# A change to a kernel

A Trainium2 kernel in raw Bass. Each change is traced through the code before it is run; then its result is given, and at the end why.

## The inputs

From the reference program:

~~~python
D_MODEL = 1024
BATCH = 1
SEQ = 1024
DEPTH = 1
DEC_BATCH = 8
DEC_SEQ = 1
PAST_LEN = 2048
PAGE_SIZE = 128
N_HEADS = 16
HEAD_DIM = 64
N_KV_HEADS = 4
GROUP = N_HEADS // N_KV_HEADS
ATTN_WIDTH = N_HEADS * HEAD_DIM
KV_WIDTH = N_KV_HEADS * HEAD_DIM
WINDOW = 128
ATTN_BLOCK = WINDOW
ATTN_SCALE = HEAD_DIM ** -0.5
NEG_BIG = -1e30
SGU_CHUNK = 128
SGU_WIDTH = D_MODEL
SGU_GROUPS = 8
SGU_GROUP_DIM = SGU_WIDTH // SGU_GROUPS
D_FF = 4 * D_MODEL
EPS = 1e-6
IN_SIZES = (SGU_WIDTH, SGU_WIDTH, ATTN_WIDTH, KV_WIDTH, KV_WIDTH, D_MODEL, D_MODEL)
IN_WIDTH = sum(IN_SIZES)
IN_OFFSETS = tuple(int(o) for o in np.cumsum(IN_SIZES)[:-1])
kernel_name = "hybrid_gated_sgu_swa_decoder_step"
_drawn_inputs = setup_inputs
def setup_inputs(seed: int = 0) -> dict:
    key = jax.random.key(seed)
    ks = jax.random.split(key, 20)
    nrm = lambda k, shape, scale: jax.random.normal(k, shape, jnp.float32) * scale
    gain = lambda k, shape: 1.0 + nrm(k, shape, 0.02)
    cache_shape = (DEPTH, DEC_BATCH, WINDOW, N_KV_HEADS, HEAD_DIM)
    return {
        "x_prompt": nrm(ks[0], (BATCH, SEQ, D_MODEL), 1.0),
        "x_sample": nrm(ks[1], (DEC_BATCH, DEC_SEQ, D_MODEL), 1.0),
        "cache_k_win": nrm(ks[2], cache_shape, 1.0),
        "cache_v_win": nrm(ks[3], cache_shape, 1.0),
        "ln1_g": gain(ks[4], (DEPTH, D_MODEL)),
        "w_in": nrm(ks[5], (DEPTH, D_MODEL, IN_WIDTH), D_MODEL ** -0.5),
        "sgu_norm_g": gain(ks[6], (DEPTH, SGU_WIDTH)),
        "sgu_w": nrm(ks[7], (DEPTH, SGU_GROUPS, SGU_CHUNK, SGU_CHUNK), 0.5 * SGU_CHUNK ** -0.5),
        "sgu_b": 1.0 + nrm(ks[8], (DEPTH, SGU_GROUPS, SGU_CHUNK), 0.1),
        "attn_sinks": nrm(ks[9], (DEPTH, N_HEADS), 1.0),
        "w_oa": nrm(ks[10], (DEPTH, SGU_WIDTH, D_MODEL), SGU_WIDTH ** -0.5),
        "w_ob": nrm(ks[11], (DEPTH, ATTN_WIDTH, D_MODEL), ATTN_WIDTH ** -0.5),
        "w_out": nrm(ks[12], (DEPTH, D_MODEL, D_MODEL), D_MODEL ** -0.5),
        "ln2_g": gain(ks[13], (DEPTH, D_MODEL)),
        "w_up": nrm(ks[14], (DEPTH, D_MODEL, D_FF), D_MODEL ** -0.5),
        "w_down": nrm(ks[15], (DEPTH, D_FF, D_MODEL), D_FF ** -0.5),
        "lnf_g": gain(ks[16], (D_MODEL,)),
    }
def setup_inputs(seed=0):
    import zlib
    import numpy as np
    out = dict(_drawn_inputs(seed))
    spreads = {}
    factors = {'ln1_g': 2.717, 'sgu_norm_g': 19.523, 'ln2_g': 3.099, 'lnf_g': 23.461, 'attn_sinks': 5.943}
    for name, (base, spread) in spreads.items():
        noise = np.random.default_rng([zlib.crc32(name.encode()), seed]).standard_normal(out[name].shape)
        drawn = base * np.exp(spread * noise) if base else spread * noise
        out[name] = __import__('jax').numpy.asarray(drawn.astype(out[name].dtype))
    for name, factor in factors.items():
        out[name] = (out[name] * factor).astype(out[name].dtype)
    return out
~~~

## The kernel

This version passes the check below. Parts that the changes do not touch are left out, as marked.

~~~python
from contextlib import ExitStack
import concourse.bass as bass
from concourse import mybir
from concourse.alu_op_type import AluOpType as ALU
F32 = mybir.dt.float32
F32R = mybir.dt.float32r
ACT = mybir.ActivationFunctionType
ds = bass.ds
class Chain:
    def __init__(self, eng, sem):
        self.eng, self.sem, self.n, self.local, self.outer = eng, sem, 0, 0, []
    def link(self, instruction):
# ... lines 13 to 19 left out
        before, per = self.outer.pop()
        assert self.local == per, self.local
        self.n, self.local = before + turns * per, 0
def build_trunk(nc, x_prompt, x_sample, cache_k, cache_v, ln1_g, w_in, sgu_norm_g, sgu_w, sgu_b,
                sinks, w_oa, w_ob, w_out, ln2_g, w_up, w_down, lnf_g,
                y_prompt, y_sample, k_win_p, v_win_p, k_win_s, v_win_s, sgu_v_s, x_keep, xn_keep, h_keep):
    P = 128
    SEQ, D = x_prompt.shape[1], x_prompt.shape[2]
    NB = x_sample.shape[0]
    T = SEQ + NB
    NT = 3
    TN = T // NT
    KT = D // P
    NBLK = SEQ // P
    NTOK = NBLK + 1
    W, NG, HD = cache_k.shape[2], cache_k.shape[3], cache_k.shape[4]
    H = sinks.shape[1]
# ... lines 37 to 41 left out
    ROWS = [P] * NBLK + [NB]
# ... lines 43 to 57 left out
    with ExitStack() as ctx:
# ... lines 59 to 73 left out
        xn_hi = place("xn_hi", [P, KT, T], F32R, r_0)
        xn_lo = place("xn_lo", [P, KT, T], F32R, r_0b)
# ... lines 76 to 78 left out
        x_stage = place("x_stage", [P, NTOK, D], F32, r_1)
# ... lines 80 to 96 left out
        xg = place("xg", [P, 3, KT, P], F32, r_2 + 4 * D)
# ... lines 98 to 100 left out
        x_t = place("x_t", [P, KT, T], F32, r_3)
# ... lines 102 to 119 left out
        HT = T // 2
        HN = HT // 2
        MH = KT // 2
        MW = MH * P
        wbuf = [place(f"wbuf{n}", [P, MH, MW], F32, at_) for n, at_ in enumerate(
            (r_3 + 8 * MH * HT + 4 * MH * MW + 4 * NB * HPG, r_3 + 8 * MH * HT, r_0b, r_0b + 4 * MH * MW, r_raw))]
        t_0 = place("t_0", [P, MH, HT], F32, r_0b + 8 * MH * MW)
        t_1 = place("t_1", [P, MH, HT], F32, r_0b + 8 * MH * MW + 4 * MH * HT)
        gv_row = place("gv_row", [P, D], F32, r_0b + 8 * MH * MW)
        bb = place("bb", [P, GS, P], F32, r_0b + 8 * MH * MW + 4 * D)
        vn = place("vn", [P, 2, D], F32, r_0b + 8 * MH * MW + 4 * MH * HT)
        wp_hi = place("wp_hi", [P, 2, MH, 2 * P], F32R, r_whi)
        wp_lo = place("wp_lo", [P, 2, MH, 2 * P], F32R, r_wlo)
        ident = sb("ident", [P, P])
        ones = sb("ones", [P, P])
        g1, g2 = sb("g1", [P, KT]), sb("g2", [P, KT])
        ssq, var, rstd = sb("ssq", [P, NTOK]), sb("var", [P, NTOK]), sb("rstd", [P, NTOK])
        mhalf = sb("mhalf", [P, NTOK])
        slopes, nsink = sb("slopes", [P, H]), sb("nsink", [P, H])
# ... lines 139 to 142 left out
        r_dec = region(4 * NB * H + 4 * NG * NB)
        q_dec = place("q_dec", [HD, NB, H], F32, r_dec)
        k_dec, v_dec = place("k_dec", [HD, NG, NB], F32, r_dec + 4 * NB * H), sb("v_dec", [HD, NG, NB])
        wt_dec = place("wt_dec", [NB, GS, NB], F32, r_dec)
        wt00 = place("wt00", [NB, GS], F32, r_dec + 4 * NB * H)
        r_s = region(4 * T + 8 * MH * HT)
# ... lines 149 to 158 left out
        sq_tmp = place("sq_tmp", [P, 2, HT], F32, r_s)
        rstd_b = place("rstd_b", [P, T], F32, r_s)
        xp_hi = [place(f"xp_hi{n}", [P, MH, HT], F32R, at_) for n, at_ in enumerate((r_3, r_s + 4 * T))]
        xp_lo = [place(f"xp_lo{n}", [P, MH, HT], F32R, at_ + 4 * MH * HT) for n, at_ in enumerate((r_3, r_s + 4 * T))]
        tmp = place("tmp", [P, D], F32, r_s + 4 * T)
# ... lines 164 to 169 stand in the diff
            return slice(t * P, t * P + ROWS[t])
        def sem(name):
            return ctx.enter_context(nc.semaphore(name))
        w_loaded = [sem("w_loaded0"), sem("w_loaded1")]
        w_hi_ready, w_split = sem("w_hi_ready"), sem("w_split")
        job_done = sem("job_done")
        bank_done, bank_hi, bank_free, gate_free = sem("bank_done"), sem("bank_hi"), sem("bank_free"), sem("gate_free")
        small_in, g1_in = sem("small_in"), sem("g1_in")
        const_ready = sem("const_ready")
# ... lines 179 to 185 stand in the diff
        scores_ready, scores_masked = sem("scores_ready"), sem("scores_masked")
        exp_done, rden_done, probs_ready, probs_turned = sem("exp_done"), sem("rden_done"), sem("probs_ready"), sem("probs_turned")
        pt_a, pt_v = sem("pt_a"), sem("pt_v")
        pv_done = sem("pv_done")
        o_moved = sem("o_moved")
# ... lines 191 to 200 left out
        xn_kept = [sem(f"xn_kept{n}") for n in range(3)]
# ... lines 202 to 211 left out
        xp_hi_ready, xp_split = sem("xp_hi_ready"), sem("xp_split")
# ... lines 213 to 259 left out
        def quarter(x, kh, th, n):
            return x[:, MH * kh + 2 * n:MH * kh + 2 * n + 2, th * HT:(th + 1) * HT]
# ... lines 262 to 279 left out
        def out_slot(x, i, p):
            mh, th = OUT_AT[i]
            return x[:, MH * mh + p, th * HT:(th + 1) * HT].rearrange("p (b t) -> p b t", b=2)
        def c_half(x, m):
            mh, th = C_ORDER[m // 2]
            return x[:, MH * mh + 2 * (m % 2):MH * mh + 2 * (m % 2) + 2, th * HT:(th + 1) * HT]
# ... lines 286 to 290 left out
        def keep_half(x, m):
            mh, th = C_ORDER[m // 2]
            row = (MH * mh + 2 * (m % 2)) * P
            return x[row:row + 2 * P, th * HT:(th + 1) * HT].rearrange("(k p) t -> p k t", p=P)
        @block.sync
        def _(sp):
# ... lines 297 to 306 stand in the diff
                    sp.dma_start(dst, src).then_inc(w_loaded[s], 16)
# ... lines 308 to 325 stand in the diff
                    sp.dma_start(dst[0, :, 0:W - 1].rearrange("b t g d -> b (t g d)"),
                                 src[0, :, 1:W].rearrange("b t g d -> b (t g d)")).then_inc(win_stored, 16)
            with sp.Fori(0, KT // 2) as i:
                for s in range(2):
                    load_block(i * 2 + JB + s, s, w_in, 0, i * 2 * P + s * P + OGB)
            def load_quarter(g, name):
# ... lines 332 to 334 left out
                row, col = row + kh * MH * P, col + mh * MW
                sp.dma_start(wbuf[roles(g)[name[:2]]][:, :, :],
                             w[row:row + MW, col:col + MW].rearrange("(k p) n -> p k n", p=P)).then_inc(wb_loads(g, name)[0], 16)
            def bring(g, x, kept, quarter_, landed):
                kh, th = quarter_
                if quarter_ == (1, 1):
                    sp.wait_ge(xp_split, 2 * 7 * (g + 1))
# ... lines 342 to 344 left out
                sp.dma_start(x[:, MH * kh:MH * kh + MH, cols],
                             kept[MH * P * kh:MH * P * (kh + 1), cols].rearrange("(k p) t -> p k t", p=P)).then_inc(landed[quarter_], 16)
# ... lines 347 to 352 left out
            sp.wait_ge(job_done, JW + 1)
            load_quarter(0, "21")
            load_quarter(0, "22")
            for g in range(NM):
                for w in range(14):
                    if g == G_OB and w in (9, 10, 11, 12):
                        bring(g, xn, xn_keep, ((1, 0), (0, 0), (0, 1), (1, 1))[w - 9], xn_in)
# ... lines 360 to 368 left out
                    if g == G_U and w == 0:
                        sp.wait_ge(vn_ready, NTOK)
                        sp.dma_start(sgu_v_s[0, :, 0, :], vn[0:NB, NBLK % 2, :]).then_inc(vs_stored, 16)
# ... lines 372 to 389 left out
                    if g == G_V and w == 10:
                        sp.wait_ge(xp_split, 2 * (7 * G_V + 6))
                        sp.dma_start(gv_row[:, :], sgu_norm_g.to_broadcast([P, D])).then_inc(gain_in, 16)
                        sp.dma_start(bb[:, :, :].rearrange("p g t -> p (g t)"),
                                     sgu_b.rearrange("a g t -> a (g t)").to_broadcast([P, GS * P])).then_inc(gain_in, 16)
            sp.wait_ge(xp_split, 2 * 7 * (NM - 1))
            sp.dma_start(gf_row[:, :], lnf_g.rearrange("(a n) -> a n", a=1).to_broadcast([P, D])).then_inc(gf_in, 16)
            for t in range(NTOK):
                sp.wait_ge(y_ready, t + 1)
                dst = y_prompt[0, t * P:(t + 1) * P, :] if t < NBLK else y_sample[:, 0, :]
                sp.dma_start(dst, y_t[0:ROWS[t], t % YS, :]).then_inc(y_stored[t % YS], 16)
            for s in range(YS):
                sp.wait_ge(y_stored[s], 16 * ((NTOK + YS - 1 - s) // YS))
# ... lines 403 to 406 left out
        def _(pool):
            chain = Chain(pool, chain_p)
            pool.sem_inc(w_split, 2)
            pool.sem_inc(job_done, 1)
            pool.sem_inc(bank_free, NT)
# ... lines 412 to 419 left out
            for t in range(NTOK):
                r = ROWS[t]
                pool.wait_ge(sq_done, t + 1)
                chain.link(nc.gpsimd.tensor_scalar(var[0:r, t:t + 1], ssq[0:r, t:t + 1], 1.0 / D, EPS,
                                                   ALU.mult, ALU.add))
                nc.gpsimd.tensor_tensor(rstd[0:r, t:t + 1], var[0:r, t:t + 1], mhalf[0:r, 0:1],
                                        ALU.pow).then_inc(rstd_done, 1)
# ... lines 427 to 432 stand in the diff
                nc.gpsimd.tensor_tensor(xg[:, t % 3, :, 0:r], x_t[:, :, toks(t)],
                                        g1[:, :].unsqueeze(2).to_broadcast([P, KT, r]), ALU.mult).then_inc(xg_done, 1)
            for h in range(H):
                nc.gpsimd.memset(slopes[:, h:h + 1], 2.0 ** (-8.0 * (h + 1) / H))
            nc.gpsimd.memset(ones[:, :], 1.0)
# ... lines 438 to 444 left out
            def unit(u, slot, b):
# ... lines 446 to 448 left out
                nc.gpsimd.tensor_tensor(p, p, rden[:, slot, :].unsqueeze(2).to_broadcast([P, HPG, 2 * P - lo]),
                                        ALU.mult).then_inc(probs_ready, 1)
            pool.wait_ge(nsink_ready, 1)
            def bias(g):
                nc.gpsimd.tensor_copy(nsink_g[:, :], nsink[:, g * HPG:(g + 1) * HPG])
                nc.gpsimd.tensor_tensor(
                    abias[:, :, :], dist8[:, :].unsqueeze(1).to_broadcast([P, HPG, 2 * P]),
                    slopes[:, g * HPG:(g + 1) * HPG].unsqueeze(2).to_broadcast([P, HPG, 2 * P]),
                    ALU.mult).then_inc(abias_ready, 1)
            bias(0)
            for u in range(NU):
                if u % NBLK == NBLK - 1 and u + 1 < NU:
                    pool.wait_ge(scores_masked, u + 1)
                    bias(u // NBLK + 1)
                unit(u, u % 2, u % NBLK)
# ... lines 464 to 539 left out
            for t in range(NTOK):
                r = ROWS[t]
                pool.wait_ge(y_sq, t + 1)
                chain.link(nc.gpsimd.tensor_scalar(var[0:r, t:t + 1], ssq[0:r, t:t + 1], 1.0, EPS, ALU.mult, ALU.add))
# ... lines 544 to 546 left out
        def _(act):
            def copy(dst, src):
                return nc.scalar.activation(dst, src, ACT.Copy)
            def copy_scaled(dst, src, scale):
                return nc.scalar.activation(dst, src, ACT.Copy, scale=scale)
            with nc.allow_non_contiguous_dma(reason="gains to partitions, 4 KB"):
# ... lines 553 to 555 left out
            def w_high(j):
                act.wait_ge(w_loaded[j % 2], j // 2 * 32 + 32)
                if j >= 2:
                    act.wait_ge(job_done, j)
                copy(w_hi[:, j % 2], raw[:, j % 2]).then_inc(w_hi_ready, 1)
            def high(t):
                r = ROWS[t]
# ... lines 563 to 581 stand in the diff
                cols = slice(b * TN, (b + 1) * TN)
                act.wait_ge(*((bank_done, 2 * j + b + 1) if b < 2 else (job_done, j + 2)))
                if j >= JB:
                    copy(gate_b[:, j - JB, cols], ps[:, b, 0:TN]).then_inc(bank_hi if n < NS else gate_free, 1)
                    return
                par, pair = j // 3 % 2, j % 3 - 1
                if pair < 0:
                    copy(kv_t[par][:, cols], ps[:, b, 0:TN])
                    for half in range(2):
                        last = copy(k_hi[par][half * HD:(half + 1) * HD, cols], ps[0:HD, b, 0:TN])
                else:
                    for half in range(2):
                        last = copy(q_st[par][0:HD, 2 * pair + half, cols], ps[half * HD:(half + 1) * HD, b, 0:TN])
                last.then_inc(bank_hi, 1)
            def exps(u):
                slot, lo = u % 2, P if u % NBLK == 0 else 0
# ... lines 598 to 603 left out
            def move_pt(u):
# ... lines 605 to 607 left out
                copy(p_t[:, 1, :, :], ps[:, 4 + 2 * (u % 2), :].rearrange("p (h q) -> p h q", h=HPG)).then_inc(pt_a, 1)
            def out(u):
                g, b = u // NBLK, u % NBLK
                act.wait_ge(pv_done, u + 1)
                copy(b_all[:, 2 * g:2 * g + 2, b * P:(b + 1) * P],
                     ps[:, 7, 0:2 * P].rearrange("p (t q) -> p t q", t=2)).then_inc(o_moved, 1)
            w_high(1)
            for n in range(3 * NT):
                if n == NT:
                    for slot in range(3):
                        act.wait_ge(xn_kept[slot], 3 * 16)
                bank_high(n)
                if n in (2, 5):
                    w_high(n // NT + 2)
            act.wait_ge(x_kept, 16)
# ... lines 623 to 643 left out
            for dst, src in ((ck, cache_k), (cv, cache_v)):
                act.dma_start(dst[:, :, :], src[0].rearrange("b w g d -> w b (g d)")).then_inc(cache_in, 16)
# ... lines 646 to 649 left out
            for b in range(NB):
# ... lines 651 to 653 left out
                copy(ck_t[:, b % 2, :, :], ps[0:HD, 6 + b % 2, :].rearrange("p (g w) -> p g w", g=NG)).then_inc(dk_moved, 1)
# ... lines 655 to 668 left out
            def w_high_piece(h):
                g, i, q = h // 14, h // 2 % 7, h % 2
                act.wait_ge(*((job_done, JW + h) if h < 2 else (prod_done, 2 * (h - 1))))
# ... lines 672 to 677 left out
                copy(wp_hi[:, h % 2], w_source(g, i, q)).then_inc(wp_hi_ready, 1)
            def x_high(n, half):
# ... lines 680 to 699 left out
                copy(xp_hi[n % 2][:, 2 * half:2 * half + 2, :], x_source(g, i, half)).then_inc(xp_hi_ready, 1)
# ... lines 701 to 729 left out
            def square(m):
                th = C_ORDER[m // 2][1]
                act.wait_ge(*c_moved(G_OUT, m))
                if m in (0, 4):
                    dst = sq_acc[:, :, th * HT:(th + 1) * HT]
                    act.wait_ge(xp_split, 2 * (7 * G_OUT + 6) + 1)
                else:
                    dst = sq_tmp[:, :, :]
                    act.wait_ge(sq_added, (1, 2, 3, 5, 6, 7).index(m))
                nc.scalar.activation(dst, c_half(res, m), ACT.Square).then_inc(sq_ready, 1)
            act.wait_ge(db_ready, 1)
            with nc.allow_non_contiguous_dma(reason="one number of each group"):
                act.dma_start(wt00[:, :], sgu_w[0, :, 0, 0:1].rearrange("g s -> s g").to_broadcast([NB, GS])).then_inc(gain_in, 16)
# ... lines 743 to 748 left out
            for h in range(HALVES):
# ... lines 750 to 763 left out
                if g == G_OB and w < KT:
# ... lines 765 to 768 left out
                if g == G_V and w == 13:
                    for t in range(NTOK):
                        r, bank = ROWS[t], 2 * (t % 2)
# ... lines 772 to 776 left out
                        nc.scalar.activation(vn[0:r, t % 2, :].rearrange("p (a b) -> p a b", a=2), ps[0:r, bank:bank + 2, :],
# ... lines 778 to 780 left out
            for t in range(NTOK):
                r, bank = ROWS[t], 2 * (t % 4)
# ... lines 783 to 785 left out
                nc.scalar.activation(y_junk[0:r, :, :], ps[0:r, bank:bank + 2, :], ACT.Square, scale=float(D) ** -0.5,
                                     accum_out=ssq[0:r, t:t + 1]).then_inc(y_sq, 1)
        @block.vector
        def _(dve):
            chain = Chain(dve, chain_v)
            tt, ts, cp = nc.vector.tensor_tensor, nc.vector.tensor_scalar, nc.vector.tensor_copy
# ... lines 792 to 807 stand in the diff
                dve.wait_ge(bank_hi, n + 1)
                if j >= JB:
                    dve.sem_inc(bank_free, 1)
                    return
                par, g, pair = j // 3 % 2, j // 3, j % 3 - 1
                dec = slice(TN - NB, TN)
                for half in range(2):
                    rows = slice(half * HD, (half + 1) * HD)
                    if pair < 0:
                        last = tt(k_lo[par][rows, cols], ps[0:HD, b, 0:TN], k_hi[par][rows, cols].bitcast(F32), ALU.subtract)
                    else:
                        h = 2 * pair + half
                        last = tt(q_st[par][HD:P, h, cols], ps[rows, b, 0:TN], q_st[par][0:HD, h, cols].bitcast(F32), ALU.subtract)
                        if b == NT - 1:
                            last = cp(q_dec[:, :, g * HPG + h], ps[rows, b, dec])
                if pair < 0 and b == NT - 1:
                    cp(k_dec[:, g, :], ps[0:HD, b, dec])
                    last = cp(v_dec[:, g, :], ps[HD:P, b, dec])
                last.then_inc(bank_free, 1)
            def mask(u):
                slot, lo = u % 2, P if u % NBLK == 0 else 0
# ... lines 829 to 831 left out
                if u % NBLK == 0:
                    dve.wait_ge(abias_ready, u // NBLK + 1)
                cp(prob[:, slot, :, 2 * P], nsink_g[:, :])
# ... lines 835 to 844 left out
            def move_pt(u):
# ... lines 846 to 848 left out
                if u % NBLK == 0:
                    dve.sem_inc(pt_v, 1)
                else:
                    cp(p_t[:, 0, :, :], ps[:, 3 + 2 * (u % 2), :].rearrange("p (h q) -> p h q", h=HPG)).then_inc(pt_v, 1)
            def move_v(g, n):
                dve.wait_ge(kv_turned, 3 * g + n + 1)
                if n == 1:
                    if g >= 1:
                        dve.wait_ge(tail_out, 64 * g)
                    cp(kv_tail[:, 0, :], ps[:, 7, 3 * P:4 * P]).then_inc(tail_ready, 1)
# ... lines 859 to 861 left out
            dve.wait_ge(small_in, 32)
            ts(nsink[:, :], nsink[:, :], -1.0, None, ALU.mult).then_inc(nsink_ready, 1)
# ... lines 864 to 867 left out
            for u in range(NU):
# ... lines 869 to 878 left out
                if b == 2:
                    dve.wait_ge(kv_turned, 3 * g + 3)
                    cp(kv_tail[0:NB, 1, :], ps[0:NB, 7, 0:P]).then_inc(tail_ready, 1)
# ... lines 882 to 897 left out
            tt(prod_t[:, :, :].rearrange("p b (g h) -> p b g h", g=NG), q_dec[:, :, :].rearrange("p b (g h) -> p b g h", g=NG),
               k_dec[:, :, :].rearrange("p g b -> p b g").unsqueeze(3).to_broadcast([HD, NB, NG, HPG]),
               ALU.mult).then_inc(dprod_ready, 1)
            split_lo(JB + 5, 1)
            dve.wait_ge(dst_done, NB)
            cp(st_sb[:, :], ps[:, 5, 0:P]).then_inc(dst_moved, 1)
# ... lines 904 to 911 left out
            ts(dself[:, :], ident[:, :], dprob[:, W:W + 1], None, ALU.mult).then_inc(dprobs, 1)
            split_lo(JB + 7, 1)
            dve.wait_ge(dp_turned, 1)
            cp(dp_t[:, :, :].rearrange("p b h -> p (b h)"), ps[:, 3, 0:P]).then_inc(dp_moved, 1)
# ... lines 916 to 927 left out
            def w_low_piece(h):
                g, i, q = h // 14, h // 2 % 7, h % 2
                dve.wait_ge(wp_hi_ready, h + 1)
                tt(wp_lo[:, h % 2], w_source(g, i, q), wp_hi[:, h % 2].bitcast(F32), ALU.subtract).then_inc(wp_split, 1)
            def x_low(n, half):
                two = slice(2 * half, 2 * half + 2)
                dve.wait_ge(xp_hi_ready, 2 * n + half + 1)
                tt(xp_lo[n % 2][:, two, :], x_source(n // 7, n % 7, half), xp_hi[n % 2][:, two, :].bitcast(F32),
                   ALU.subtract).then_inc(xp_split, 1)
            def out_dve(h):
# ... lines 938 to 940 left out
                for p in (2 * (h % 2), 2 * (h % 2) + 1):
# ... lines 942 to 948 left out
                    tt(slot, slot, banks(p), ALU.subtract if minus else ALU.add).then_inc(out_v, 1)
            def finish_up(g, m):
# ... lines 951 to 953 left out
                nc.vector.scalar_tensor_tensor(
                    out=c, in0=c, scalar=0.0, in1=rstd_b[:, th * HT:(th + 1) * HT].unsqueeze(1).to_broadcast([P, 2, HT]),
                    op0=ALU.max, op1=ALU.mult).then_inc(fin_v, 1)
            def finish_a(m):
                dve.wait_ge(*act_done(G_U, m))
                a_ = c_half(mix, m)
                tt(a_, a_, c_half(gate, m), ALU.mult).then_inc(fin_v, 1)
            def finish_ob(m):
                mh, n = C_ORDER[m // 2][0], m % 2
                dve.wait_ge(*c_moved(G_OB, m))
                dve.wait_ge(gate_ready, MH * mh + 2 * n + 2)
                c = c_half(gate, m)
                tt(c, c, c_half(gate_b, m), ALU.mult).then_inc(fin_v, 1)
            def finish_oa(m):
# ... lines 968 to 970 left out
                tt(c, c, c_half(gate, m), ALU.mult).then_inc(fin_v, 1)
            def blocks(g, n):
                return [[quarter(x_of[g], kh, th, n) for th in range(2)] for kh in range(2)]
            def x_sum1(g, n):
                b = blocks(g, n)
                if g == G_OB:
                    dve.wait_ge(job_done, JW + 1)
# ... lines 978 to 980 left out
                elif g == G_U:
                    dve.wait_ge(mix_ready, NTOK)
# ... lines 983 to 986 left out
                tt(x_source(g, 5, n), b[0][0], b[0][1], ALU.subtract).then_inc(t_added, 1)
            def x_sum2(g, n):
# ... lines 989 to 991 left out
                elif g == G_U:
                    dve.wait_ge(vs_stored, 16)
                    dve.wait_ge(mixed, NTOK)
                dve.wait_ge(t_added, t_count(g, 1 + n))
                nc.vector.scalar_tensor_tensor(out=x_source(g, 2, n), in0=b[1][1], scalar=-1.0, in1=x_source(g, 5, n),
                                               op0=ALU.mult, op1=ALU.subtract).then_inc(t_added, 1)
            def x_sum3(g, n):
                b = blocks(g, n)
                tt(x_source(g, 3, n), b[1][1], b[0][1], ALU.subtract).then_inc(t_added, 1)
            def x_sum4(g, n):
                b = blocks(g, n)
                nc.vector.scalar_tensor_tensor(out=x_source(g, 4, n), in0=x_source(g, 2, n), scalar=-1.0, in1=b[1][0],
                                               op0=ALU.mult, op1=ALU.subtract).then_inc(t_added, 1)
# ... lines 1005 to 1029 left out
            cp(wt[:, :, :], ps[:, 6:8, :].rearrange("p a (g q) -> p (a g) q", q=P)).then_inc(wt_ready, 1)
            w_low_piece(0)
            def scale_v(t):
                r, bank = ROWS[t], 2 * (t % 2)
                dve.wait_ge(v_rstd, t + 1)
                dve.wait_ge(v_sq, t + 1)
                nc.vector.scalar_tensor_tensor(
                    out=vn[0:r, t % 2, :].rearrange("p (a b) -> p a b", a=2), in0=ps[0:r, bank:bank + 2, :],
                    scalar=rstd[0:r, t:t + 1], in1=gv_row[0:r, :].rearrange("p (a b) -> p a b", a=2),
                    op0=ALU.mult, op1=ALU.mult).then_inc(vn_ready, 1)
            def move_mixed(t):
                r, bank = ROWS[t], 4 + 2 * (t % 2)
# ... lines 1042 to 1045 left out
            for h in range(HALVES):
# ... lines 1047 to 1051 left out
                if (g, w) == (G_UP, 3):
                    for n, (bank, t0, t1) in enumerate(RB):
                        dve.wait_ge(rb_ready, n + 1)
                        w_ = min(t1 * P, T) - t0 * P
                        cp(rstd_b[:, t0 * P:t0 * P + w_], ps[:, bank, 0:w_]).then_inc(rb_moved, 1)
# ... lines 1057 to 1070 left out
                for e, m in finished(g, w):
                    if e == G_U:
                        if m == 0:
                            dve.wait_ge(mix_ready, NTOK)
# ... lines 1075 to 1079 left out
                if (g, w) == (G_V, 13):
                    out_dve(h)
                    dve.wait_ge(gain_in, 3 * 16)
                    for t in range(NTOK):
                        if t < 2:
                            scale_v(t)
                    for t in range(NTOK):
                        move_mixed(t)
                        if t + 2 < NTOK:
# ... lines 1089 to 1091 left out
            for t in range(NTOK):
                r, bank = ROWS[t], 2 * (t % 4)
# ... lines 1094 to 1096 left out
                nc.vector.scalar_tensor_tensor(
                    out=y_t[0:r, t % YS, :].rearrange("p (a b) -> p a b", a=2), in0=ps[0:r, bank:bank + 2, :],
                    scalar=rstd[0:r, t:t + 1], in1=gf_row[0:r, :].rearrange("p (a b) -> p a b", a=2),
                    op0=ALU.mult, op1=ALU.mult).then_inc(y_ready, 1)
        @block.tensor
        def _(pe):
# ... lines 1103 to 1120 stand in the diff
            pe.wait_ge(const_ready, 1)
            def spread(t):
                pe.wait_ge(rstd_done, t + 1)
                if t >= 2:
# ... lines 1125 to 1144 stand in the diff
                    pe.wait_ge(bank_free, n0 + NT + 6 + ((b + 1) * P - 1) // TN + 1)
                pe.wait_ge(pt_a, u + 1)
                pe.wait_ge(pt_v, u + 1)
                keys = slice((b - 1) * P + lo, (b + 1) * P)
                for h in range(HPG):
                    c = (h % 2) * 2 * P
                    for n, k_ in enumerate((k_hi[par], k_lo[par])):
# ... lines 1152 to 1154 left out
            def turn_probs(u, b):
                pe.wait_ge(probs_ready, u + 1)
                for kb in range(1 if b == 0 else 0, 2):
                    for h in range(HPG):
                        last = turn(ps[:, 3 + 2 * (b % 2) + kb, h * P:(h + 1) * P], prob[:, b % 2, h, kb * P:(kb + 1) * P])
                last.then_inc(probs_turned, 1)
            def values(u, par, b):
                pe.wait_ge(pt_a, u + 3)
                pe.wait_ge(pt_v, u + 3)
                pe.wait_ge(o_moved, u + 1)
                first = 1 if b == 0 else 0
                for kb in range(first, 2):
                    for odd in range(2):
                        last = mm(ps[odd * HD:(odd + 1) * HD, 7, 0:2 * P], v_dup[par][:, b - 1 + kb, :],
# ... lines 1169 to 1175 stand in the diff
                for par in range(2):
                    g, u0 = gp * 2 + par, gp * 2 * NBLK + par * NBLK
                    n0 = gp * 6 * NT + par * 3 * NT
                    def next_bank(m):
                        bank(gp * 6 + 3 * par + 3 + m // NT, n0 + 3 * NT + m, (par + 1 + m // NT) % 2, m % NT)
                    scores(u0, n0, par, 0)
                    next_bank(0)
                    for b in range(NBLK):
                        if b + 1 < NBLK:
                            scores(u0 + b + 1, n0, par, b + 1)
                        if b < 2:
                            pe.wait_ge(o_moved, u0 + b + 1)
                            for t in range(4):
                                last = turn(ps[:, 7, t * P:(t + 1) * P], kv_t[par][:, (4 * b + t) * P:(4 * b + t + 1) * P])
                            last.then_inc(kv_turned, 1)
                        if b == 2:
                            pe.wait_ge(o_moved, u0 + b + 1)
                            turn(ps[0:NB, 7, 0:P], kv_t[par][:, SEQ:T]).then_inc(kv_turned, 1)
# ... lines 1194 to 1200 left out
            def gate_bank(m):
                if m < NT:
                    pe.wait_ge(bank_free, NS + m + 1)
                else:
                    pe.wait_ge(gate_free, m - NT + 1)
                n = NS + m
                bank(n // NT, None, n // NT % 2, n % NT)
# ... lines 1208 to 1211 left out
            for b in range(NB + 1):
                if b < NB:
                    if b >= 2:
                        pe.wait_ge(dk_moved, b - 1)
                    for g in range(NG):
                        last = turn(ps[0:HD, 6 + b % 2, g * P:(g + 1) * P], ck[:, b, g * HD:(g + 1) * HD])
# ... lines 1218 to 1246 left out
            for m in range(10, 15):
                gate_bank(m)
                if m == 12:
                    pe.wait_ge(sgu_masked, 1)
                    pe.wait_ge(db_ready, 1)
                    for g in range(GS):
                        last = turn(ps[:, 6 + g // 4, (g % 4) * P:(g % 4 + 1) * P], sgu_raw[:, g, :])
                    last.then_inc(wt_turned, 1)
            pe.wait_ge(gate_free, 15)
            def sums(bank):
                pe.wait_ge(sq_added, 6)
                pe.wait_ge(sq_ready, 8)
                for t in range(NTOK):
                    for row in range(2):
                        last = mm(ps[0:ROWS[t], bank, t:t + 1], sq_acc[:, row, toks(t)], ones[:, 0:1],
                                  start=(row == 0), stop=(row == 1))
                return last
            def turn_v(t):
                r, bank = ROWS[t], 2 * (t % 2)
                pe.wait_ge(*act_done(G_V, 3 if t < 4 else 7))
                pe.wait_ge(*(moved(G_V, 6, t) if t < 2 else (vn_ready, t - 1)))
                for k in range(KT):
                    last = turn(ps[0:r, bank + k // 4, (k % 4) * P:(k % 4 + 1) * P], mix[:, k, toks(t)])
                last.then_inc(vt_turned, 1)
            def mix_v(t):
                r, bank = ROWS[t], 4 + 2 * (t % 2)
                pe.wait_ge(vn_ready, t + 1)
                pe.wait_ge(*(moved(G_V, 6, 2 + t) if t < 2 else (mix_ready, t - 1)))
                for g in range(GS):
                    w_ = wt[:, g, :] if t < NBLK else wt_dec[:, g, :]
                    last = mm(ps[:, bank + g // 4, (g % 4) * P:(g % 4) * P + r], vn[0:r, t % 2, g * P:(g + 1) * P], w_,
                              start=True, stop=True)
                last.then_inc(mixed, 1)
            def product(g, i, p):
# ... lines 1281 to 1283 left out
                if n > 0:
                    pe.wait_ge(*(moved(g, i - 1, p) if i > 0 else moved(g - 1, 6, p)))
                if n == 0 and p == 2:
                    pe.wait_ge(wt_ready, 1)
                if n == 7 * G_U:
# ... lines 1289 to 1299 stand in the diff
                last.then_inc(prod_done, 1)
            def turn_y(t):
                r, bank = ROWS[t], 2 * (t % 4)
                if t < 4:
                    pe.wait_ge(*moved(NM - 1, 6, t))
# ... lines 1305 to 1307 left out
                for k in range(KT):
                    last = turn(ps[0:r, bank + k // 4, (k % 4) * P:(k % 4 + 1) * P], res[:, k, toks(t)])
                last.then_inc(y_turned, 1)
            for n in range(7 * NM):
                for p in range(4):
# ... lines 1313 to 1320 left out
                    if n == 7 * G_V + 6 and p == 3:
                        turn_v(1)
                        for t in range(NTOK):
                            mix_v(t)
                            if t + 2 < NTOK:
# ... lines 1326 to 1329 left out
                    if n == 7 * G_UP + 1 and p == 1:
                        pe.wait_ge(rs_ready, 1)
                        for m, (bank, t0, t1) in enumerate(RB):
                            if m >= 2:
                                pe.wait_ge(rb_moved, m - 1)
                            for t in range(t0, t1):
                                last = spread_rstd(ps[:, bank, (t - t0) * P:(t - t0) * P + ROWS[t]], t)
                            last.then_inc(rb_ready, 1)
            for t in range(2, NTOK):
                turn_y(t)
_INS = ["x_prompt", "x_sample", "cache_k_win", "cache_v_win", "ln1_g", "w_in", "sgu_norm_g", "sgu_w", "sgu_b",
        "attn_sinks", "w_oa", "w_ob", "w_out", "ln2_g", "w_up", "w_down", "lnf_g"]
# ... lines 1342 to 1362 left out
~~~

## The check

Each version is built for the chip and then run in the instruction-level simulator with its race detector on. The run must end, and the outputs must be finite and agree with the reference within bounds. A version can fail by a data race, a semaphore race, a deadlock, NaN or inf, wrong values, a read of memory that it has not written, or a refusal by the build. The simulator fills memory that was never written with NaN and refuses most reads of bytes that still belong to an earlier tile.

## Change 1, to the kernel above

~~~diff
--- before.py
+++ after.py
@@ -164,6 +164,10 @@
         ps = ctx.enter_context(nc.psum_tensor("ps", [P, 8, 512], F32))
         def pset(s, rows=slice(0, P)):
             return ps[rows, 3 * s:3 * s + 3, 0:TN]
+        KA = KT // 2
+        def turned(t):
+            first = 2 + 2 * (t % 2)
+            return ps[:, first:first + 2, :].rearrange("p a (k q) -> p (a k) q", q=P)
         def by3(ap):
             return ap.rearrange("p (b t) -> p b t", b=NT)
         def toks(t):
@@ -179,7 +183,7 @@
         chain_a, chain_v, chain_p = sem("chain_a"), sem("chain_v"), sem("chain_p")
         x_in = [sem(f"x_in{t}") for t in range(NTOK)]
         sq_done, rstd_done, rstd_spread = sem("sq_done"), sem("rstd_done"), sem("rstd_spread")
-        xt_done, xt_moved, x_kept = sem("xt_done"), sem("xt_moved"), sem("x_kept")
+        xt_done, xt_moved, xt_moved_v, x_kept = (sem(n) for n in ("xt_done", "xt_moved", "xt_moved_v", "x_kept"))
         xg_done, xn_ready, xhi_done, xn_done = sem("xg_done"), sem("xn_ready"), sem("xhi_done"), sem("xn_done")
         abias_ready = sem("abias_ready")
         kv_turned, v_moved, tail_ready, tail_out = sem("kv_turned"), sem("v_moved"), sem("tail_ready"), sem("tail_out")
@@ -297,10 +301,6 @@
             for t in range(NBLK):
                 sp.dma_start(x_stage[:, t, :], x_prompt[0, t * P:(t + 1) * P, :]).then_inc(x_in[t], 16)
             sp.dma_start(x_stage[0:NB, NBLK, :], x_sample[:, 0, :]).then_inc(x_in[NBLK], 16)
-            with nc.allow_non_contiguous_dma(reason="gains to partitions, 4 KB each"):
-                for dst, src in ((g2, ln2_g[0]),):
-                    sp.dma_start(dst[:, :], src.rearrange("(k p) -> p k", p=P)).then_inc(small_in, 16)
-            sp.dma_start(nsink[:, :], sinks.to_broadcast([P, H])).then_inc(small_in, 16)
             def load(j, s, two):
                 sp.wait_ge(w_split, j + 1)
                 for dst, src in two:
@@ -308,18 +308,25 @@
             def load_block(j, s, w, row, col):
                 halves = w[ds(row, D), ds(col, P)].rearrange("(two k p) n -> two p k n", two=2, p=P)
                 load(j, s, [(raw[:, s, h * KT // 2:(h + 1) * KT // 2, :], halves[h]) for h in (1, 0)])
+            def keep_xn(t):
+                sp.wait_ge(xn_ready, t + 1)
+                sp.dma_start(xn_keep[:, toks(t)].rearrange("(k p) t -> p k t", p=P),
+                             xg[:, t % 3, :, 0:ROWS[t]]).then_inc(xn_kept[t % 3], 16)
             for g in range(NG):
                 j, s = 3 * g, g % 2
                 load(j, s, [(raw[:, s, :, half * HD:(half + 1) * HD],
                              w_in[:, g * HD + col:(g + 1) * HD + col].rearrange("(k p) n -> p k n", p=P))
                             for half, col in ((0, OK), (1, OVA))])
+                if g == 0:
+                    for t in range(3):
+                        keep_xn(t)
                 load_block(j + 1, 1 - s, w_in, 0, g * 2 * P + OQ)
                 if g == 0:
-                    for t in range(NTOK):
-                        r = ROWS[t]
-                        sp.wait_ge(xn_ready, t + 1)
-                        sp.dma_start(xn_keep[:, toks(t)].rearrange("(k p) t -> p k t", p=P),
-                                     xg[:, t % 3, :, 0:r]).then_inc(xn_kept[t % 3], 16)
+                    with nc.allow_non_contiguous_dma(reason="gains to partitions, 4 KB"):
+                        sp.dma_start(g2[:, :], ln2_g[0].rearrange("(k p) -> p k", p=P)).then_inc(small_in, 16)
+                    sp.dma_start(nsink[:, :], sinks.to_broadcast([P, H])).then_inc(small_in, 16)
+                    for t in range(3, NTOK):
+                        keep_xn(t)
                 load_block(j + 2, s, w_in, 0, g * 2 * P + P + OQ)
                 if g in (1, 2):
                     dst, src = ((k_win_s, cache_k), (v_win_s, cache_v))[g - 1]
@@ -427,6 +434,7 @@
                 if t == 0:
                     pool.wait_ge(g1_in, 16)
                 pool.wait_ge(xt_moved, t + 1)
+                pool.wait_ge(xt_moved_v, t + 1)
                 if t >= 3:
                     pool.wait_ge(xn_done, t - 2)
                     pool.wait_ge(xn_kept[t % 3], 16 * (t // 3))
@@ -563,19 +571,21 @@
                 act.wait_ge(xn_ready, t + 1)
                 copy(xn_hi[:, :, toks(t)], xg[:, t % 3, :, 0:r]).then_inc(xhi_done, 1)
             for t in range(NTOK):
-                r, first = ROWS[t], 2 * (t % 3)
+                r = ROWS[t]
                 act.wait_ge(x_in[t], 16)
                 if t >= 1:
                     act.wait_ge(sq_done, t)
                 nc.scalar.activation(tmp[0:r, :], x_stage[0:r, t, :], ACT.Square,
                                      accum_out=ssq[0:r, t:t + 1]).then_inc(sq_done, 1)
                 act.wait_ge(xt_done, t + 1)
-                copy(x_t[:, :, toks(t)], ps[:, first:first + 2, :].rearrange("p a (k q) -> p (a k) q", q=P)[:, :, 0:r]).then_inc(xt_moved, 1)
-                if t >= 1:
-                    high(t - 1)
-                if t == NBLK - 3:
+                copy(x_t[:, 0:KA, toks(t)], turned(t)[:, 0:KA, 0:r]).then_inc(xt_moved, 1)
+                if t >= 2:
+                    high(t - 2)
+                if t == 4:
                     w_high(0)
+            high(NTOK - 2)
             high(NTOK - 1)
+            act.wait_ge(xt_moved_v, NTOK)
             act.dma_start(x_keep.rearrange("(k p) t -> p k t", p=P), x_t[:, :, :]).then_inc(x_kept, 16)
             def bank_high(n):
                 j, b = n // NT, n % NT
@@ -792,16 +802,28 @@
             def split_lo(j, s):
                 dve.wait_ge(w_hi_ready, j + 1)
                 tt(w_lo[:, s], raw[:, s], w_hi[:, s].bitcast(F32), ALU.subtract).then_inc(w_split, 1)
-            for t in range(NTOK):
-                r = ROWS[t]
+            def copy_xt(t):
+                dve.wait_ge(xt_done, t + 1)
+                cp(x_t[:, KA:KT, toks(t)], turned(t)[:, KA:KT, 0:ROWS[t]]).then_inc(xt_moved_v, 1)
+            def scale_x(t):
                 dve.wait_ge(xg_done, t + 1)
                 dve.wait_ge(rstd_spread, t + 1)
-                x_ = xg[:, t % 3, :, 0:r]
-                tt(x_, x_, ps[:, 6 + t % 2, 0:r].unsqueeze(1).to_broadcast([P, KT, r]), ALU.mult).then_inc(xn_ready, 1)
+                x_ = xg[:, t % 3, :, 0:ROWS[t]]
+                tt(x_, x_, ps[:, 6 + t % 2, 0:ROWS[t]].unsqueeze(1).to_broadcast([P, KT, ROWS[t]]), ALU.mult).then_inc(xn_ready, 1)
+            def low(t):
                 dve.wait_ge(xhi_done, t + 1)
-                tt(xn_lo[:, :, toks(t)], x_, xn_hi[:, :, toks(t)].bitcast(F32), ALU.subtract).then_inc(xn_done, 1)
-                if t == NBLK - 4:
+                tt(xn_lo[:, :, toks(t)], xg[:, t % 3, :, 0:ROWS[t]], xn_hi[:, :, toks(t)].bitcast(F32), ALU.subtract).then_inc(xn_done, 1)
+            for t in range(NTOK):
+                copy_xt(t)
+                if t >= 1:
+                    scale_x(t - 1)
+                if t >= 2:
+                    low(t - 2)
+                if t == 4:
                     split_lo(0, 0)
+            scale_x(NTOK - 1)
+            low(NTOK - 2)
+            low(NTOK - 1)
             def bank_low(n):
                 j, b = n // NT, n % NT
                 cols = slice(b * TN, (b + 1) * TN)
@@ -1103,18 +1125,19 @@
             mm = nc.tensor.matmul
             def turn(out, in_, r=P):
                 return nc.tensor.transpose(out, in_, ident[0:r, 0:r])
-            def bank(j, n, s, b, ready=None):
+            def bank(j, n, s, b, ready=None, ks=range(KT)):
                 if b == 0:
                     pe.wait_ge(w_split, j + 3)
                 if ready is not None:
                     pe.wait_ge(xn_done, ready)
                 if n is not None:
                     pe.wait_ge(bank_free, n + 1)
-                for k in range(KT):
+                for k in ks:
                     for p, (w, x) in enumerate(((w_hi, xn_hi), (w_hi, xn_lo), (w_lo, xn_hi))):
                         last = mm(ps[:, b, 0:TN], w[:, s, k, :], x[:, k, b * TN:(b + 1) * TN],
                                   start=(k == 0 and p == 0), stop=(k == KT - 1 and p == 2))
-                last.then_inc(bank_done if b < NT - 1 else job_done, 1)
+                if k == KT - 1:
+                    last.then_inc(bank_done if b < NT - 1 else job_done, 1)
             def spread_rstd(place_, t):
                 r = ROWS[t]
                 return mm(place_, rstd[0:r, t:t + 1].to_broadcast([r, P]), ident[0:r, 0:r], start=True, stop=True)
@@ -1125,20 +1148,24 @@
                     pe.wait_ge(xn_ready, t - 1)
                 spread_rstd(ps[:, 6 + t % 2, 0:ROWS[t]], t).then_inc(rstd_spread, 1)
             for t in range(NTOK):
-                r, first = ROWS[t], 2 * (t % 3)
+                r = ROWS[t]
                 pe.wait_ge(x_in[t], 16)
-                if t >= 3:
-                    spread(t - 3)
-                    pe.wait_ge(xt_moved, t - 2)
+                if t >= 2:
+                    pe.wait_ge(xt_moved, t - 1)
+                    pe.wait_ge(xt_moved_v, t - 1)
                 for k in range(KT):
-                    last = turn(ps[:, first + k // 4, (k % 4) * P:(k % 4) * P + r], x_stage[0:r, t, k * P:(k + 1) * P], r)
+                    last = turn(turned(t)[:, k, 0:r], x_stage[0:r, t, k * P:(k + 1) * P], r)
                 last.then_inc(xt_done, 1)
-            spread(NTOK - 3)
-            pe.wait_ge(xt_moved, NTOK - 2)
-            bank(0, 0, 0, 0, ready=3)
+                if t >= 2:
+                    spread(t - 2)
+                if t >= 7:
+                    bank(0, 0, 0, 0, ready=3, ks=range((t - 7) * KT // 2, (t - 6) * KT // 2))
             spread(NTOK - 2)
+            bank(0, 1, 0, 1, ready=6, ks=range(KT // 2))
             spread(NTOK - 1)
+            bank(0, 1, 0, 1, ks=range(KT // 2, KT))
             pe.wait_ge(xt_moved, NTOK)
+            pe.wait_ge(xt_moved_v, NTOK)
             def scores(u, n0, par, b):
                 lo, slot = P if b == 0 else 0, b % 2
                 if b in (0, 2, 5):
@@ -1169,7 +1196,7 @@
                                   p_t[:, kb, :, :].rearrange("p (t r) q -> p r t q", r=2)[:, odd],
                                   start=(kb == first), stop=(kb == 1))
                 last.then_inc(pv_done, 1)
-            for n in range(1, 3 * NT):
+            for n in range(2, 3 * NT):
                 b = n % NT
                 bank(n // NT, n, n // NT % 2, b, ready=min(NTOK, -(-(b + 1) * TN // P)))
             with pe.Fori(0, NG // 2) as gp:
@@ -1289,11 +1316,11 @@
                     pe.wait_ge(*((vn_ready, NTOK) if p < 2 else (mix_ready, NTOK)))
                 passes = ((wp_hi, xp_hi), (wp_hi, xp_lo), (wp_lo, xp_hi))
                 first = i in (0, 1, 5)
-                for k in range(MH):
-                    if p == 0 and k % 2 == 0:
-                        pe.wait_ge(xp_split, 2 * n + k // 2 + 1)
-                    for m, (w, x) in enumerate(passes):
-                        for b in range(2):
+                for b in range(2):
+                    for k in range(MH):
+                        if p == 0 and b == 0 and k % 2 == 0:
+                            pe.wait_ge(xp_split, 2 * n + k // 2 + 1)
+                        for m, (w, x) in enumerate(passes):
                             last = mm(ps[:, 2 * p + b, 0:HN], w[:, (2 * n + p // 2) % 2, k, p % 2 * P:(p % 2 + 1) * P],
                                       x[n % 2][:, k, b * HN:(b + 1) * HN], start=(first and k == 0 and m == 0),
                                       stop=(k == MH - 1 and m == 2), skip_group_check=not first)
~~~

### Trace

1. The diff, hunk by hunk.
 - PSUM helpers: `KA = KT // 2 = 4`; `turned(t)` views banks 2,3 (t even) or 4,5 (t odd) as [128, 8, 128]. Formerly banks 0..5 were used by `t % 3`.
 - Semaphores: new `xt_moved_v`.
 - SP: the g2 and sinks loads move after the second weight load; `keep_xn(0..2)` precede that load and `keep_xn(3..8)` follow it.
 - Pool: an added wait on `xt_moved_v`.
 - ACT: copies k 0..3 of x_t; `high` lags by 2; `w_high(0)` at t=4; a new wait before the x_keep DMA.
 - DVE: `copy_xt`, `scale_x`, `low` in a skewed loop.
 - PE: `bank` gains `ks`; transposes, spreads and two split bank groups are interleaved; the later loop starts at n=2.
 - PE `product`: b becomes the outer loop.

2. Constants: T=1032, TN=344, KT=8, NTOK=9, NT=3, HT=516, HN=258. `turned(t)[:, k, 0:r]` lands in bank first + k//4 at column (k%4)*128, as the old expression did. Bank stride 512 equals 4*128, so the (a k) merge is a single stride. At t=8, r=8 and only columns 0:8 of each block are written and read. No unwritten PSUM is read.

3. Can ACT and DVE meet in one bank while both copy tile t? ACT reads `turned(t)[:, 0:KA]`, which is bank `first`; DVE reads `KA:KT`, bank `first+1`. The Trainium skill's PSUM page makes two engines in one bank and quadrant an error, reads included; the banks here differ. PE may meanwhile write tile t+1 in the other pair. For tile t it waits `xt_moved >= t-1` and `xt_moved_v >= t-1`: at t=2 this is 1, the copies of tile 0; at t=8 it is 7, the copies of tile 6, which had banks 2,3. Both halves are covered.

4. Who uses banks 0, 1, 6 and 7 meanwhile? Bank 0 holds job 0's group b=0 from t=7, bank 1 its b=1; no transpose touches either now. `spread(t)` uses 6 + t%2, and before t>=2 it waits `xn_ready >= t-1`, meaning `scale_x(t-2)` has finished reading that bank. For t=8 that is 7, `scale_x(6)`, bank 6. Correct.

5. Do the split groups accumulate properly? At t=7 `ks` is range(0,4); at t=8 range(4,8). `start` is set only at k==0, p==0; `stop` and the increment only at k==7. Between the halves PE writes banks 2,3 and 6, and `first_mm` clears only its own bank, so bank 0's bits survive. Bank 1's halves are split by `spread(8)` into bank 6. `bank_done` becomes 1, then 2, matching ACT's `2 * j + b + 1` for b=0,1. The later loop starts at n=2, so no group is repeated.

6. Are the operands of these groups ready? Bank 0 reads columns 0:344, within tiles 0..2, `ready=3`. Bank 1 reads 344:688, within tiles 3 (and the end of 2) to 5, `ready=6`. `xn_done` comes from `low`, which waits `xhi_done`, so it covers xn_hi too. Weights: b==0 waits `w_split >= 3`, the initial 2 plus `split_lo(0, 0)`. The second half of bank 1 passes no `ready`, but PE had already passed 6 and the columns are the same. Bank 2 (n=2) comes after `xt_moved` and `xt_moved_v` reach 9, so tile 8's copies out of banks 2,3 are complete; it also waits `xn_done` 9, which covers the readers of banks 6,7.

7. Does the skewed pipeline close a cycle? DVE trip t waits for `rstd_spread >= t` in `scale_x(t-1)`; PE issues `spread(t-1)` in its trip t+1 after `turn(t+1)`, which needs copies of tile t-1 only. Both precede on ACT and DVE.
 Trip 0: DVE copies tile 0. Trip 1: copies tile 1, then `scale_x(0)` needs spread(0), PE trip 2, which needs copies of tile 0. Met.
 Trip 4: `copy_xt(4)` needs turn(4), which needs copies of tile 2. `scale_x(3)` needs spread(3), PE trip 5, which needs copies of tile 3 and `xn_ready` 2. `low(2)` needs `high(2)` from ACT trip 4, which needs `xn_ready` 3 from DVE trip 3. `split_lo` needs `w_high(0)` on ACT trip 4. Met.
 Trip 8: `scale_x(7)` needs spread(7), issued after the PE loop, needing `xn_ready` 6 from DVE trip 6. `low(6)` needs `high(6)`, ACT trip 8.

8. Could PE's bank waits stall a spread that DVE needs? At t=7 `xn_done` 3 and `w_split` 3 come from DVE trip 4, whose latest need is spread(3), issued in PE trip 5. After the loop spread(7) is issued first, then bank 1 waits `xn_done` 6, `low(5)` in DVE trip 7; that trip needs spread(6), already issued in PE trip 8, and `high(5)` in ACT trip 7. No wait depends on spread(8) until `scale_x(8)`. Closed.

9. Pool: at t=3 it needs `xn_done` 1 (`low(0)`, DVE trip 2) and `xn_kept[0]` 16. At t=8 it needs `xn_done` 6 and `xn_kept[2]` 32. `low(5)` is in DVE trip 7, which needs `xg_done` 7, Pool trip 6. No cycle. xg slot reuse: overwriting slot t%3 waits `low(t-3)`, which follows `high(t-3)`, and waits the matching keep DMA. Three slots hold the extra lag because those waits bound it.

10. Does `low` read xg stale after `scale_x` on the same engine? The skill's Vector page warns that a DVE read-after-write needs a semaphore. `low(t)` waits `xhi_done >= t+1`; ACT sets it after its own wait `xn_ready >= t+1`, the increment of `scale_x(t)`. The order is transitive, including the tail pair `low(7)`, `low(8)`.

11. SP: `load(0)` is ahead of the keeps as before, and `keep_xn(2)` now holds `load_block(1)` until `xn_ready` 3. `w_high(0)` needs only `w_loaded[0]` 32, issued before. `load_block(1)` waits `w_split` 2, initially met; `w_high(1)` follows ACT's loop. `load_block(2)` waits 3, from DVE trip 4. `keep_xn(3)` is needed by Pool t=6 and comes after DMA issues without waits on the loop. g2 and sinks still total 32 on `small_in`; DVE's `dve.wait_ge(small_in, 32)` precedes the nsink use. The reader of g2 is in omitted lines; nothing printed waits earlier on `small_in`.

12. x_t: the upper half is now written by DVE. Pool waits both counters to t+1 before reading. The x_keep DMA: `act.wait_ge(xt_moved_v, NTOK)` covers DVE's half; ACT's own half is covered because `high(8)` waited `xn_ready` 9, behind Pool's `xt_moved` 9. Both copies are fp32 PSUM to SBUF, legal for ACT and DVE. `xt_moved_v` has one incrementer and is never cleared.

13. `w_high(0)` moves from t=5 to 4. It writes w_hi slot 0 from raw slot 0, both loaded under `w_loaded[0]`; the first reader waits `w_split`. The placements of those buffers are left out, but x_stage was still live at t=5 before as well.

14. `product`: does bank b=1 run before its operands? For p==0, b==0 waits `xp_split` 2n+1 at k=0 and 2n+2 at k=2, before any b==1 matmul; later p follow in PE order. Each bank still receives k 0..3 by 3 passes, start at k=0,m=0, stop at k=3,m=2. `last` is b=1,k=3,m=2, the last issued; the skill states that matmuls complete in program order, so `prod_done` covers both banks. Wait for `moved` precedes the loop.

15. Weighing: no fault found. The riskiest new access is DVE's read of the upper transpose bank while PE reuses it; `pe.wait_ge(xt_moved_v, t - 1)` closes it, and `pe.wait_ge(xt_moved, NTOK)` and `pe.wait_ge(xt_moved_v, NTOK)` together close banks 2 to 5. The remaining doubt is in omitted placements and any unseen wait on `small_in`. The forecast is a pass.

Verdict before the run: it passes the check (chance of passing: 90 in 100).

### Result

The version passed the check. It also gave the right result on a Trainium2 chip.

## Why change 1 passed

A near version failed with a data race:

~~~text
PsumBankConflict: PSUM bank conflict (core 0): Activation READ(ps) and the earlier DVE READ(ps) both use PSUM bank 3, partitions 0-31, and nothing orders them: the earlier instruction is DVE instruction #1 and engine Activation is only synchronized with DVE instructions through #0.
Prior Instruction I-3378 : DVE TensorCopy wait:S[xt_done]>=1 out=[dt.float32@x_t_75_set+5160:[[8256, 128], [1032, 3], [1, 128]]] in=[dt.float32@ps_set+1664:[[4096, 128], [1, 384]]]  update:S[xt_moved_v]++1
[cut]
~~~

From that version to this one:

~~~diff
--- before.py
+++ after.py
@@ -165,5 +165,5 @@
         def pset(s, rows=slice(0, P)):
             return ps[rows, 3 * s:3 * s + 3, 0:TN]
-        KA = 5
+        KA = KT // 2
         def turned(t):
             first = 2 + 2 * (t % 2)
~~~

The easiest place to break was the split of the transpose evacuation between two engines: ACT copies `turned(t)[:, 0:KA, 0:r]` while DVE copies `turned(t)[:, KA:KT, 0:ROWS[t]]`, and both wait only on `xt_done`, so nothing orders the two reads. `turned(t)` covers two banks of four 128-column blocks each. With `KA = KT // 2`, which is 4, ACT reads only bank `first` and DVE only bank `first + 1`.

The near version had `KA = 5`. ACT's share then took block 4, the first block of the second bank, while DVE read blocks 5 to 7 of that bank. The message shows this: DVE's input is `[1, 384]` at element offset 1664, which is the start of bank 3 (3 × 512 = 1536) plus one block of 128, and the Activation read uses bank 3 too, with "nothing orders them". The bank number 3 is that of an even tile, and `xt_done` at 1 makes it tile 0.

The rule is the PSUM page's and the message's alike: two engines may not access one bank and quadrant at once, two reads included and disjoint columns included. Reuse of the pair by PE is closed separately by `pe.wait_ge(xt_moved, t - 1)` and `pe.wait_ge(xt_moved_v, t - 1)`.

The trace in hindsight. The forecast was right. Step 3 decided it: it placed ACT in bank `first` and DVE in `first+1` and cited the rule that covers reads; the near version's message confirms that this split is what matters. Step 15 is less apt: it ranks DVE's read against PE's reuse as riskiest, whereas the near run broke on DVE against ACT, closed by `KA = KT // 2`. Step 13 is wrong in two details that do not change the verdict: only `raw` is loaded under `w_loaded[0]`, since `w_hi` is written by ACT's copy, and the first reader of `w_hi` is `split_lo`, which waits `w_hi_ready`, while PE is the one that waits `w_split`. Steps 11 and 13 rested on left-out lines (the reader of g2, the placements of `raw` and `w_hi`); the pass settles both doubts for the simulator, and the right result on the chip agrees.

To carry over. When one engine's PSUM evacuation is split between two engines that wait on the same producer, check that the split index falls on a bank boundary: reads of disjoint columns in one bank and quadrant still conflict.
